# A change to a kernel

A Trainium2 kernel in raw Bass. Each change is traced through the code before it is run; then its result is given, and at the end why.

## The inputs

From the reference program:

~~~python
D_MODEL = 1024
BATCH = 1
SEQ = 1024
DEPTH = 2
DEC_BATCH = 8
DEC_SEQ = 4
PAST_LEN = 4096
PAGE_SIZE = 128
N_MIXERS = 2
HEAD_DIM = 64
A_HEADS = 12
A_KV_HEADS = 4
A_GROUP = A_HEADS // A_KV_HEADS
WINDOW = 128
BLOCK = 128
W_BUF = min(WINDOW, PAST_LEN)
B_WIDTH = 768
B_GROUPS = 4
B_GROUP_DIM = B_WIDTH // B_GROUPS
CHUNK = 128
X_HEADS = 4
X_WIDTH = X_HEADS * HEAD_DIM
N_MEM = 256
D_FF = 2816
CONV_W = 3
N_A = (DEPTH + 1) // 2
N_B = DEPTH // 2
A_Q = A_HEADS * HEAD_DIM
A_KV = A_KV_HEADS * HEAD_DIM
A_IN = A_Q + 2 * A_KV + X_WIDTH
A_OUT = A_Q + X_WIDTH
B_IN = 2 * B_WIDTH + X_WIDTH
B_OUT = B_WIDTH + X_WIDTH
EPS = 1e-6
NEG = -1e30
kernel_name = 'swa_sink_gmlp_chunk_memattn_convffn_step'
~~~

The reference program's inputs, by name, type and shape:

~~~text
x_prompt: float32 [1, 1024, 1024]
x_sample: float32 [8, 4, 1024]
cache_win_k: float32 [1, 8, 128, 4, 64]
cache_win_v: float32 [1, 8, 128, 4, 64]
cache_mem_k: float32 [2, 8, 256, 4, 64]
cache_mem_v: float32 [2, 8, 256, 4, 64]
state_conv: float32 [2, 8, 2, 2816]
mem_prompt: float32 [1, 256, 1024]
norm1_g: float32 [2, 1024]
norm2_g: float32 [2, 1024]
mem_norm_g: float32 [2, 1024]
w_in_a: float32 [1, 1024, 1536]
q_norm_a: float32 [1, 64]
k_norm_a: float32 [1, 64]
sinks_a: float32 [1, 12]
w_out_a: float32 [1, 1024, 1024]
w_in_b: float32 [1, 1024, 1792]
v_norm_b: float32 [1, 768]
w_s_b: float32 [1, 4, 128, 128]
b_s_b: float32 [1, 4, 128]
w_out_b: float32 [1, 1024, 1024]
w_mem_kv: float32 [2, 1024, 512]
xq_norm: float32 [2, 64]
xk_norm: float32 [2, 64]
w_ffn_in: float32 [2, 1024, 5632]
conv_w: float32 [2, 3, 2816]
conv_b: float32 [2, 2816]
w_down: float32 [2, 2816, 1024]
~~~

## The kernel

This version passes the check below. Parts that the changes do not touch are left out, as marked.

~~~python
from contextlib import ExitStack
import concourse.bass as bass
from concourse import mybir
F32 = mybir.dt.float32
F32R = mybir.dt.float32r
ACT = mybir.ActivationFunctionType
ALU = mybir.AluOpType
AX = mybir.AxisListType.X
P = 128
D_MODEL = 1024
KD = D_MODEL // P
SEQ = 1024
DEC_BATCH = 8
DEC_SEQ = 4
TS = DEC_BATCH * DEC_SEQ
T = TS + SEQ
NCH = 3
CH = T // NCH
BLOCK = 128
NB = SEQ // BLOCK
HD = 64
A_KV = 4
N_MEM = 256
# ... lines 24 to 28 left out
IN_A, IN_B, OUT_U = 12, 14, 8
FFN_UNITS = 3 * NF
R_INA = 0
R_OUTA = R_INA + IN_A
R_FFN = [R_OUTA + OUT_U, 0]
R_INB = R_FFN[0] + 2 * NF
R_OUTB = R_INB + IN_B
R_FFN[1] = R_OUTB + OUT_U
S_INA = N_MEMU
S_OUTA = S_INA + IN_A
S_FFN = [S_OUTA + OUT_U, 0]
S_INB = S_FFN[0] + FFN_UNITS
S_OUTB = S_INB + IN_B
S_FFN[1] = S_OUTB + OUT_U
N_STREAM = S_FFN[1] + FFN_UNITS
SEL_ALL = 10
ALL_ROW = 20
NSEL = 11
N_SSQ = (KD - 1) * NCH
RING = 4
KEYS_S = BLOCK + TS
def unit_tiles(layer):
# ... lines 51 to 73 stand in the diff
for _u in range(2, IN_A):
    FRONT.append(("in", _u))
    if _u < 6:
# ... lines 77 to 82 stand in the diff
    if layer == 0:
        out += [("swa", q, 2 * b) for q in range(6) for b in range(NB // 2)]
    return out
def item(layer, n):
    kind, q, b = item_pairs(layer)[n // 2]
    return kind, q, b + n % 2
def down_bank(q, last):
    return (3 + (q + 1) % 5) if not last else [0, 1, 2, 6, 7][q] if q < 5 else 3 + q % 5
# ... lines 91 to 108 left out
def hybrid_step(nc, d, o, slopes):
    ctx = ExitStack()
    with ctx:
        cursor = [(nc.sbuf_base + 31) // 32 * 32]
# ... lines 113 to 117 left out
        def put(name, shape, dt=F32):
            t = nc.alloc_sbuf_tensor_at(name, shape, dt, offset=cursor[0])
            cursor[0] += size(shape)
            return t
        def sem(name):
            return ctx.enter_context(nc.semaphore(name))
# ... lines 124 to 128 left out
        sel = put("sel", [P, NSEL, 32])
        gain = put("gain", [P, 6, KD])
        hgain = put("hgain", [P, 6])
        qgain = put("qgain", [P, 3])
        vgain = put("vgain", [P, 6])
        cols = put("cols", [P, 8])
# ... lines 135 to 140 left out
        state_in = put("state_in", [P, NF, 16])
        state_out_at = cursor[0]
# ... lines 143 to 151 stand in the diff
        h_at = cursor[0]
        h_hi = put("h_hi", [P, KD, T], F32R)
        h_lo = put("h_lo", [P, KD, T], F32R)
        r_at = cursor[0]
        cursor[0] = h_at
        s_k = put("s_k", [P, 2, DEC_BATCH, KEYS_S])
        s_v = put("s_v", [P, DEC_BATCH, 256])
        s_mk = [put("s_mk", [P, 2, DEC_BATCH, N_MEM])] * 2
# ... lines 160 to 163 left out
        assert cursor[0] <= r_at
        cursor[0] = r_at
        z = put("z", [P, IN_B, T])
        assert cursor[0] <= r_at + 50688 + 9216
        cursor[0] = r_at + size([P, IN_A, T])
        v_tok_at = cursor[0]
        v_tok = put("v_tok", [P, NB + 1, 256])
        sel_at = cursor[0]
        sel_t = put("sel_t", [3 * 32, NSEL, P])
# ... lines 173 to 178 stand in the diff
        mix_at = cursor[0]
        z_sq = put("z_sq", [P, 2, T])
        hole_at = cursor[0]
        mv_t = put("mv_t", [P, 4, N_MEM])
        mem_rb = put("mem_rb", [P, N_MEM])
        hole_end = cursor[0]
        cursor[0] = v_tok_at + size([P, NB + 1, 256]) - size([96, CH])
        rstd_hi = put("rstd_hi", [96, CH], F32R)
        assert cursor[0] <= sel_at
        cursor[0] = v_tok_at
        mem_x = put("mem_x", [P, KD, N_MEM])
        cursor[0] = r_at
# ... lines 191 to 194 left out
        cursor[0] = r_at + 8 * size([P, T])
        x_sq.append(put("x_sq1", [P, KD // 2, T]))
        assert cursor[0] <= r_at + IN_A * size([P, T])
        cursor[0] = r_at + 10 * size([P, T])
        mem_sq = put("mem_sq", [P, 2, N_MEM])
        mem_ssq = put("mem_ssq", [P, N_MEM])
        assert cursor[0] <= r_at + 11 * size([P, T])
        cursor[0] = r_at + 11 * size([P, T])
        mk_sq = put("mk_sq", [P, 4, N_MEM])
        cursor[0] = mix_at
        s_exp = put("s_exp", [P, RING, 2, 258])
        s_raw = put("s_raw", [P, 2, 2, 258])
        bias = put("bias", [P, 2, 2, 256])
# ... lines 208 to 211 left out
        stat = put("stat", [P, 4, 3, 2])
        end_a = cursor[0]
        cursor[0] = r_at + 10 * size([P, T])
        p_t = put("p_t", [P, 2, 2 * 2 * P])
        cursor[0] = keep_at
# ... lines 217 to 221 left out
        z_sq1 = put("z_sq1", [P, 2, T])
        cursor[0] = gate_at + 32
# ... lines 224 to 226 left out
        cursor[0] = gate_at
# ... lines 228 to 231 left out
        cursor[0] = end_b
# ... lines 233 to 235 left out
        cursor[0] = r_at
# ... lines 237 to 245 left out
        cursor[0] = top - (2 * size([P, T]) + size([P, 4, CH]) + 2 * size([P, CH]))
        assert cursor[0] >= mix_at, (cursor[0], mix_at)
        ssq = put("ssq", [P, T])
        sq_ring = put("sq_ring", [P, 4, CH])
        assert hole_at >= mix_at + size([P, 2, T]) and hole_end <= cursor[0]
        root = put("root", [96, CH])
        rstd_at = cursor[0]
        rstd = put("rstd", [96, CH])
        after_rstd = cursor[0]
        cursor[0] = rstd_at
        rstd_lo = put("rstd_lo", [96, CH], F32R)
        cursor[0] = after_rstd
        rb_at = cursor[0]
        assert stat_at >= rb_at and hole_end <= rstd_at - size([96, CH])
        rb = put("rb", [P, T])
        assert mix_at + size([P, 2, T]) <= rb_at and gate_at + size([P, 2, T]) <= rb_at
        assert end_a <= top and end_b <= top, (end_a, end_b, top)
        ps = ctx.enter_context(nc.psum_tensor("ps", [P, 8, 512], F32))
# ... lines 264 to 272 left out
        hi_cut = sem("hi_cut")
        prepped = sem("units_prepared")
        proj = sem("chunks_projected")
        freed = [sem(f"chunks_taken{s}") for s in range(2)]
        squared = sem("squares_written")
        squared_x = sem("x_squares_written")
        first_landed, first_hi, first_lo = sem("first_half_landed"), sem("first_half_high"), sem("first_half_low")
        first_scaled = sem("first_units_scaled")
        ssq_added = sem("squares_added")
# ... lines 282 to 287 stand in the diff
        h_cut = sem("h_high_parts")
        h_ready = sem("h_low_parts")
        outs = sem("outputs_written")
        state_stored = sem("conv_state_written")
# ... lines 292 to 299 stand in the diff
        mem_vd = sem("mem_v_taken")
        mem_ksq = sem("mem_k_squared")
        mem_proj, mem_taken = sem("mem_projected"), sem("mem_projections_taken")
        mx = []
# ... lines 304 to 306 left out
        for l in range(2):
            names = ("z_sq", "z_stat", "z_root", "z_rstd", "z_spread", "z_normed", "turned", "turned_taken",
# ... lines 309 to 328 left out
        def _(sp):
# ... lines 330 to 332 left out
            def load_x(j, ks, c):
                cs = slice(c * CH, (c + 1) * CH)
                sp.dma_start(x[:, ks, cs], d["x_t"][:, ks, cs]).then_inc(x_landed[j], 16)
            first = d["w"][S_INA + unit_tiles(0)[0]]
# ... lines 337 to 385 left out
        def _(pool):
# ... lines 387 to 414 left out
            def low_ffn(l):
# ... lines 416 to 424 left out
                    low_up(n + 8, (n0 + 8) % 2, 0)
                n = n0 + 6 * (NG - 1)
# ... lines 427 to 432 stand in the diff
                m = mx[l]
                pool.wait_ge(proj, 3 * ((R_INA + IN_A) if l == 0 else (R_INB + IN_B)))
                pool.memset(q_pad[:, :, :, :], 0.0).then_inc(m["qpad_zeroed"], 1)
                se, st = (s_exp, stat) if l == 0 else (s_exp1, stat1)
                ss = s_stat if l == 0 else s_stat1
                def make_bias(ij):
                    i, j = ij // 3, ij % 3
                    for half in range(2):
                        pool.tensor_scalar(bias[:, ij % 2, half, :], nd_p[:, :], float(slopes[6 * i + 3 * half + j]),
                                           1.0, ALU.mult, ALU.mult).then_inc(m["bias_made"], 1)
# ... lines 443 to 463 left out
                for it, (kind, q, b) in enumerate(item_pairs(l)):
                    normalise(2 * it)
                    normalise(2 * it + 1)
                    if l == 0 and it == 1:
                        pool.wait_ge(m["z_normed"], 30)
# ... lines 469 to 472 left out
                    if kind == "swa" and b == 0 and 1 <= q < 5:
                        pool.wait_ge(m["ready"], 2 * it)
# ... lines 475 to 480 stand in the diff
                    add_squares(2, range(N_SSQ))
                    low_pairs(S_INB + 2, IN_B // 2 - 1)
                    mg = mx[1]
# ... lines 484 to 493 left out
        def _(pe):
# ... lines 495 to 510 left out
            def unit(n, r, slot, w=None, early=None, after=None, cut=None, ws=None, inside=None):
                pe.wait_ge(prepped, n + 1)
                for c in range(NCH):
                    pe.wait_ge(freed[slot], 3 * r + c - 2)
                    if early is not None:
                        early(c)
                    if cut is not None:
                        chunk(slot, slot, c, CUT_ORDER[cut],
                              lambda k: pe.wait_ge(mx[cut]["o_done"], KD * c + CUT_ORDER[cut].index(k) + 1))
                    else:
                        landed = None
                        if w is not None:
                            landed = (lambda k: pe.wait_ge(h_ready, KD * NCH * w + KD * c + k + 1))
                        if inside is not None:
                            landed = (lambda k: inside(c, k))
# ... lines 526 to 553 stand in the diff
                    for c in range(NCH):
                        mm = pe.matmul(ps[32 * c:32 * c + 32, 7, 0:CH], sel[:, SEL_ALL, :],
                                       x_sq[k // 4][:, k % 4, c * CH:(c + 1) * CH], start=(k == 0), stop=(k == KD - 1),
                                       skip_group_check=True)
                if ks[-1] == KD - 1:
                    mm.then_inc(ssq_sum, 1)
            def mem_unit(n, r, u):
                l, bank = r // 4, 3 * ((u + 1) % 2) + r % 2
                pe.wait_ge(prepped, n + 1)
                if r % 2 == 0:
                    pe.wait_ge(freed[(u + 1) % 2], 3 * ((u + 1) // 2))
                landed = (lambda k: pe.wait_ge(mem_hr, KD * l + k + 1)) if r % 4 == 0 else None
                products(ps[:, bank, 0:N_MEM], lambda k: w_hi[:, n % 2, k * P:(k + 1) * P],
                         lambda k: w_lo[:, n % 2, k * P:(k + 1) * P], lambda k: hm_hi[:, k, :],
                         lambda k: hm_lo[:, k, :], range(KD), landed=landed).then_inc(mem_proj, 1)
# ... lines 569 to 580 stand in the diff
                        if q < 2 and k == 0:
# ... lines 582 to 591 left out
            def front_spreads():
                pe.wait_ge(consts2, 16)
                pe.wait_ge(recip, 1)
                pe.wait_ge(freed[1], 3)
                for c in range(NCH):
# ... lines 597 to 636 stand in the diff
                    pe.wait_ge(sel_cut, 1)
                    pe.wait_ge(mem_kn, 4)
                    pe.wait_ge(m["z_rstd"], 1)
                else:
                    pe.wait_ge(m["z_normed"], 2 * j)
                if j == 12:
                    pe.wait_ge(m["z_rstd"], 2)
                for part in (rstd_hi, rstd_lo):
                    for i in range(2 * j, 2 * j + 2):
                        t, c = NORM_ORDER[i] // NCH, NORM_ORDER[i] % NCH
                        rows = slice(32 * c, 32 * c + 32)
# ... lines 648 to 735 left out
            def gate(first_scores):
                m = mx[1]
                tiles = [("s", 0)] + [("p", b) for b in range(NB)]
                pe.wait_ge(m["masked"], 2)
# ... lines 740 to 746 stand in the diff
                        t0 = 0 if kind == "s" else TS + b * BLOCK
# ... lines 748 to 879 left out
            for l in range(2):
                m = mx[l]
                s0, r0, nu = (S_INA, R_INA, IN_A) if l == 0 else (S_INB, R_INB, IN_B)
                tiles = stat_tiles(l)
                if l == 0:
                    front()
                    for n, (kind, q) in enumerate(FRONT):
                        if n >= 2 and kind == "in":
                            def after(c):
                                if q == 2 and c == 0:
                                    front_spreads()
                                if q == 2 and c == 2:
                                    mem_stat()
                                for idx in STAT_AT.get((q, c), []):
                                    if idx == 8:
                                        pe.wait_ge(m["z_normed"], 24)
                                    mixer_stats(l, m, idx, idx in (0, 8), idx in (7, 9))
                                if (q, c) in MEM_AT:
                                    memory_step(MEM_AT[q, c])
                                if c == 2 and set_at(q, 3, 0) is not None:
                                    z_set(set_at(q, 3, 0))
                            def inside(c, k):
                                if set_at(q, c, k) is not None:
                                    z_set(set_at(q, c, k))
                            def early(c):
                                if 3 <= q <= 6 and c < 2:
                                    pe.wait_ge(mem_taken, 2 * (q - 3) + c + 1)
# ... lines 907 to 932 stand in the diff
                    unit(s0 + s, r0 // 2, s, cut=l if s == 0 else None)
                with pe.Fori(1, OUT_U // 2) as i:
                    for s in range(2):
                        unit(2 * i + s0 + s, i + r0 // 2, s)
                s0, r0 = S_FFN[l], R_FFN[l]
                first_units(2 * l + 1, s0, r0 // 2)
                def down_part(q, f, last):
# ... lines 940 to 974 left out
                def group(grp, last, first=False):
# ... lines 976 to 978 left out
                    early = None if first else (lambda c: pe.wait_ge(dn_added, prev - 4 + c))
# ... lines 980 to 994 left out
        def _(act):
            def scopy(out, in_):
                return act.activation(out, in_, ACT.Copy)
            def high_of_unit(n, slot, dst, free=None, turn=None):
                act.wait_ge(raw_landed[slot], 16 * (n // 2 + 1 if turn is None else turn))
                if free is not None:
                    act.wait_ge(*free)
                if turn is not None:
                    act.wait_ge(consts, 16 * NCONST)
                scopy(dst, raw[:, slot]).then_inc(hi_cut, 1)
            def high_up(n, r):
                high_of_unit(n, n % 2, w_hi[:, r % 2], (proj, 3 * (r - 1)) if r >= 2 else None)
            def square(w, e):
                oo, c = e // NCH, e % NCH
# ... lines 1009 to 1015 stand in the diff
                    if N_SSQ * (w - 1) + p >= 4:
# ... lines 1017 to 1035 stand in the diff
                cs = slice(c * CH, (c + 1) * CH)
                act.activation(h_hi[:, k, cs], x[:, k, cs], ACT.Copy, scale=gain[:, g_i, k:k + 1]) \
# ... lines 1038 to 1070 left out
            def mem_squares(ks):
                for k in ks:
                    if k >= 3:
                        act.wait_ge(mem_add, k - 2)
                    act.activation(mem_ssq[:, :] if k == 0 else mem_sq[:, k % 2, :], mem_x[:, k, :], ACT.Square) \
                        .then_inc(mem_sqd, 1)
# ... lines 1077 to 1083 stand in the diff
                if r == 5:
                    act.wait_ge(mem_taken, 6)
                    for t in range(4):
                        act.activation(mk_sq[:, t, :], mem_k[:, t, :], ACT.Square).then_inc(mem_ksq, 1)
                if r == 7:
                    act.wait_ge(mem_taken, 8)
                    act.dma_start(o["mem_v"], mv_t[:, :, :]).then_inc(mem_stored, 16)
                    act.dma_start(o["win_k_s"][:, 0:BLOCK - DEC_SEQ], d["cache_k"][:, DEC_SEQ:BLOCK]).then_inc(outs, 16)
# ... lines 1092 to 1100 stand in the diff
                    act.wait_ge(mem_vt, l + 1)
                    scopy(mem_v[:, l, :, :], ps[:, 7, :].rearrange("p (k f) -> p k f", k=2)).then_inc(mem_vd, 1)
                if u == 7:
                    act.wait_ge(mem_kn, 4)
                    act.dma_start(o["mem_k"], mem_k[:, :, :]).then_inc(outs, 16)
                    n_out[0] += 1
            def sample_step(l, step):
                m = mx[l]
# ... lines 1109 to 1215 left out
            def ffn(l):
# ... lines 1217 to 1250 left out
                def group(i, last, first=False):
# ... lines 1252 to 1268 left out
                    if not last:
                        up(i, 7, 5, 3)
                        up(i, 8, 6, 4)
                        tap2(f + 2, r + 2, 0, True)
                group(0, False, first=True)
# ... lines 1274 to 1279 stand in the diff
                nu, r0 = (IN_A, R_INA) if l == 0 else (IN_B, R_INB)
                zs = z_sq if l == 0 else z_sq1
                if l == 1:
                    norm_root(2, S_INB + 2, r0 + 2)
                    for name, t in (("ws_t", ws_t), ("ws4", ws4), ("bb", bb), ("bb4", bb4)):
                        act.dma_start(t[:, :, :], d[name]).then_inc(m["gate_in"], 16)
                for n, (kind, u) in enumerate(FRONT if l == 0 else [("in", v) for v in range(IN_B)]):
                    r = r0 + u
# ... lines 1288 to 1308 stand in the diff
                        act.wait_ge(freed[u % 2], 3 * (r // 2) + 3)
                    if l == 1 and t < 12 and u < IN_B - 1:
                        act.activation(z[:, t, :], z[:, t, :], ACT.Gelu).then_inc(m["gelud"], 1)
                    if t in tiles:
                        if l == 1 and t < 12:
                            act.wait_ge(m["gelud"], u - 1)
                        slot = u % 2
                        if l == 0 and u >= 2:
# ... lines 1317 to 1323 stand in the diff
                    if l == 0:
# ... lines 1325 to 1338 stand in the diff
                    n_out[0] += 2
                if l == 1:
                    for n in range(NB + 1):
# ... lines 1342 to 1345 left out
                        scopy(vn_tok[0:w, n % 2, :], banks(6 * (n % 2), 2, 768)[0:w]).then_inc(m["gate_taken"], 1)
# ... lines 1347 to 1355 left out
                s0, r0 = (S_OUTA, R_OUTA) if l == 0 else (S_OUTB, R_OUTB)
# ... lines 1357 to 1387 left out
            for c in range(NCH):
                cs = slice(c * CH, (c + 1) * CH)
# ... lines 1390 to 1397 left out
        def _(dve):
            TT, TSC, STT = dve.tensor_tensor, dve.tensor_scalar, dve.scalar_tensor_tensor
            def low_of_h(w, e):
                c, k = piece(e)
                g_i = (0, 2, 1, 3)[w]
                cs = slice(c * CH, (c + 1) * CH)
                dve.wait_ge(h_cut, KD * NCH * w + e + 1)
# ... lines 1405 to 1412 stand in the diff
                    STT(out=hm_lo[:, k, :], in0=mem_x[:, k, :], scalar=gain[:, 4 + l, k:k + 1],
                        in1=hm_hi[:, k, :].bitcast(F32), op0=ALU.mult, op1=ALU.subtract).then_inc(mem_hr, 1)
            def add_mem_squares():
                for k in range(1, KD):
                    dve.wait_ge(mem_sqd, k + 1)
                    if k >= 2:
                        dve.wait_ge(mem_add, k - 1)
# ... lines 1420 to 1426 stand in the diff
                dve.wait_ge(mem_proj, r + 1)
                dst = mem_k if q < 2 else mv_t
                TT(dst[:, 2 * l + q % 2, :], ps[:, 3 * ((u + 1) % 2) + r % 2, 0:N_MEM], mem_rb[:, :], ALU.mult) \
# ... lines 1430 to 1433 left out
            def take_first(q):
                u, c = FRONT_X[q]
                dve.wait_ge(proj, q + 1)
                dve.tensor_copy(z_sq[:, u, c * CH:(c + 1) * CH], ps[:, 3 * u + c, 0:CH]).then_inc(freed[u], 1)
# ... lines 1438 to 1447 left out
            for e in range(KD * NCH):
# ... lines 1449 to 1453 left out
                if e in X_LANDS:
                    dve.wait_ge(x_landed[X_LANDS.index(e)], 16)
# ... lines 1456 to 1463 left out
            TSC(nsink_p[:, :], sink_p[:, :], -1.0, None, ALU.mult).then_inc(neg, 1)
            TSC(nsink_s[:, :], sink_s[:, :], -1.0, None, ALU.mult).then_inc(neg, 1)
# ... lines 1466 to 1480 stand in the diff
                for i in range(2):
                    for half in range(2):
                        rows = slice(64 * half, 64 * half + 64)
                        at = (2 * i + half) * DEC_SEQ
                        ins = dve.tensor_copy(qv[rows, i, :, 0:4:3, at:at + DEC_SEQ],
                                              z[rows, tile(i), 0:TS].rearrange("p (c b t) -> p c b t", c=4, b=2))
                return ins
            def sample_step(l, step):
# ... lines 1489 to 1516 left out
                def outputs(tiles):
                    out = ps[:, 7, :].rearrange("p (t b r) -> p t b r", t=4, b=DEC_BATCH)
                    for t in tiles:
                        i = t // 3 if t < 6 else t - 6
                        for half in range(2):
                            rows = slice(64 * half, 64 * half + 64)
# ... lines 1523 to 1773 left out
            for l in range(2):
                m = mx[l]
                tiles = stat_tiles(l)
                nu, r0 = (IN_A, R_INA) if l == 0 else (IN_B, R_INB)
# ... lines 1778 to 1783 left out
                for n, (kind, u) in enumerate(FRONT if l == 0 else [("in", v) for v in range(IN_B)]):
# ... lines 1785 to 1794 left out
                    for c in range(NCH):
# ... lines 1796 to 1799 left out
                        dve.wait_ge(proj, 3 * (r0 + u) + c + 1)
                        if l == 1 and u == 0:
                            dve.wait_ge(rb_taken, NCH * 2 + c + 1)
                        cs = slice(c * CH, (c + 1) * CH)
                        TT(z[:, unit_tiles(l)[u], cs], ps[:, 3 * (u % 2) + c, 0:CH], rb[:, cs], ALU.mult) \
                            .then_inc(freed[u % 2], 1)
                        if l == 0 and u == 2 and c == 2:
                            mem_rstd_of_tokens()
# ... lines 1808 to 1834 stand in the diff
                        memory_step(u - 4)
                if l == 0:
                    dve.wait_ge(mem_stored, 16)
                if l == 1:
                    dve.wait_ge(m["z_normed"], 24)
                prompt_attention(l)
                r0 = R_OUTA if l == 0 else R_OUTB
                def add_out(i, s, c):
                    dve.wait_ge(proj, 6 * i + 3 * (r0 + s) + c + 1)
                    xx = x[:, bass.ds(2 * i + s, 1), c * CH:(c + 1) * CH].rearrange("p o t -> p (o t)")
                    TT(xx, xx, ps[:, 3 * s + c, 0:CH], ALU.add).then_inc(freed[s], 1)
# ... lines 1846 to 1899 left out
    tiles = lambda v: v.reshape(-1, P).T
    twice = lambda v: np.concatenate([v, v])
    gain = np.stack([tiles(a[n][l]) for n in ("norm1_g", "norm2_g", "mem_norm_g") for l in range(2)], 1)
    hgain = np.stack([twice(v) for v in (a["q_norm_a"][0], a["k_norm_a"][0], a["xq_norm"][0], a["xq_norm"][1],
                                         a["xk_norm"][0], a["xk_norm"][1])], 1)
# ... lines 1905 to 1908 left out
    cols = np.zeros((P, 8), f4)
# ... lines 1910 to 1915 left out
    sel = np.zeros((P, NSEL, 32), f4)
# ... lines 1917 to 1920 left out
    sel_t = np.tile(sel.transpose(2, 1, 0), (3, 1, 1))
# ... lines 1922 to 1942 left out
        "vgain": tiles(a["v_norm_b"][0]), "cols": cols,
# ... lines 1944 to 1976 left out
    outs = (
        y[TS:].reshape(1, SEQ, D_MODEL), y[:TS].reshape(DEC_BATCH, DEC_SEQ, D_MODEL),
        win(rows(g["win_k_p"])), win(rows(g["win_v_p"])),
        rows(g["chunk_p"]).reshape(1, 1, BLOCK, 768),
        mem(g["mem_k"]), mem(g["mem_v"]),
        state[:, 16:].reshape(2, 1, 2, D_FF),
# ... lines 1983 to 1987 left out
~~~

## The check

Each version is built for the chip and then run in the instruction-level simulator with its race detector on. The run must end, and the outputs must be finite and agree with the reference within bounds. A version can fail by a data race, a semaphore race, a deadlock, NaN or inf, wrong values, a read of memory that it has not written, or a refusal by the build. The simulator fills memory that was never written with NaN and refuses most reads of bytes that still belong to an earlier tile. The race detector takes semaphore waits and drains, with what follows from them, as order. Queue order serves between TensorE's matmuls and transposes, except in the row-tile case below; on another engine it does not order a compute instruction's write after an earlier compute instruction's read, whatever the distance. It also counts as data races, when nothing orders them, two engines on one PSUM bank and 32-partition quadrant, reads included; two matmuls from different row tiles of one tiling mode into one bank and quadrant; and two Pool instructions in which different Q7 cores both read or both write the same 16 partitions, the cores being counted from each operand's start partition. A wait on an engine's compute instruction covers its earlier compute instructions. Most reads of SBUF or PSUM bytes last written under another tensor's name are refused, padding included.

## Change 1, to the kernel above

~~~diff
--- before.py
+++ after.py
@@ -51,23 +51,15 @@
     return [8, 9, *range(8), 10, 11] if layer == 0 else [12, 13, *range(6, 12), *range(6)]
 def stat_tiles(layer):
     return unit_tiles(layer)[0:10 if layer == 0 else 8]
-def sel_of(layer, t):
-    return t if layer == 0 else SEL_ALL if t < 12 else t - 12
 NORM_ORDER = [*range(24, 30), *range(24)]
 STAT_AT = {(2, 2): [0], (3, 0): [1], (3, 2): [2], (4, 1): [3], (5, 1): [4], (6, 1): [5], (7, 1): [6], (8, 1): [7],
            (11, 0): [8, 9]}
-MEM_AT = {(6, 2): 2, (7, 0): 5, (7, 2): 3, (8, 0): 6, (8, 1): 4}
+MEM_AT = {(6, 2): 2, (7, 0): 5, (7, 2): 3, (8, 0): 6}
 SETS_AT = {9: [(0, 4), (1, 0), (1, 4), (2, 0), (2, 4), (3, 0)], 10: [(0, 4), (1, 0), (1, 4), (2, 0), (2, 4), (3, 0)],
            11: [(2, 4), (3, 0)]}
 def set_at(u, c, k):
     at = SETS_AT.get(u, [])
     return 6 * (u - 9) + at.index((c, k)) if (c, k) in at else None
-def spread_b(q):
-    parts = [6 * (i + 1) if i < NCH else 18 + i - NCH + 1 for i in range(9)]
-    s_i, for_tiles = (SEL_ALL, list(range(6, 12))) if q < NCH else (q // NCH - 1, [11 + q // NCH])
-    return s_i, q % NCH, 6 + q % 2, parts[q - 2] if q >= 2 else None, for_tiles
-def spreads_at(slot):
-    return [q for q in (slot, slot + 1) if q < 9] if slot % 2 == 0 else []
 def piece(e):
     return e // KD, e % KD
 FRONT = [("in", 0), ("in", 1)]
@@ -77,6 +69,10 @@
         FRONT += [("mem", 2 * (_u - 2)), ("mem", 2 * (_u - 2) + 1)]
 X_LANDS = [0, 2, 4, 8, 16]
 FRONT_RB = [6, 7, 5]
+NORM_BANK = [6, 7, 5]
+MEANS_AFTER = [1, 2, 9]
+def mean_bank(u, c):
+    return 6 + c if c < 2 else 3 * ((u + 1) % 2) + 2
 FRONT_X = [(0, 0), (1, 0), (0, 1), (1, 1), (0, 2), (1, 2)]
 def item_pairs(layer):
     out = [("mem", p, 2 * b) for p in range(2) for b in range(NB // 2)]
@@ -143,9 +139,9 @@
         state_out = put("state_out", [P, NF, 18])
         state_end = cursor[0]
         cursor[0] = state_at
-        mem_root_t = put("mem_root_t", [32, N_MEM])
-        cursor[0] = state_out_at
-        mem_rstd = put("mem_rstd", [32, N_MEM])
+        halves_a = put("halves_a", [P, P])
+        ones_a = put("ones_a", [P, P])
+        assert cursor[0] <= state_out_at
         cursor[0] = state_end
         mem_k = put("mem_k", [P, 4, N_MEM])
         mem_v = put("mem_v", [P, 2, 2, 256])
@@ -173,6 +169,9 @@
         keep_at = cursor[0]
         cursor[0] = sel_at
         sel_r = put("sel_r", [3 * 32, SEL_ALL, P], F32R)
+        cursor[0] = sel_at
+        halves = put("halves", [P, P])
+        ones = put("ones", [P, P])
         cursor[0] = keep_at
         nd_p = put("nd_p", [P, 2 * BLOCK])
         nd_s = put("nd_s", [P, KEYS_S])
@@ -282,6 +281,7 @@
         ssq_sum = sem("square_sums")
         rooted = sem("roots_written")
         recip = sem("rstd_written")
+        ones_made = sem("ones_made")
         sel_cut, z_hi = sem("sel_t_rounded"), sem("z_rstd_high_part")
         spread = sem("rstd_spread")
         rb_taken = sem("rstd_of_tokens_written")
@@ -292,8 +292,8 @@
         neg = sem("constants_derived")
         v_stored = sem("window_v_stored")
         n_out = [0]
-        mem_sqd, mem_add, mem_st, mem_root, mem_rs, mem_bc = (sem(f"mem_{n}") for n in
-            ("squared", "squares_added", "stat", "root", "rstd", "spread"))
+        mem_sqd, mem_add, mem_st, mem_root, mem_rs = (sem(f"mem_{n}") for n in
+            ("squared", "squares_added", "stat", "root", "rstd"))
         mem_hc, mem_hr = (sem(f"mem_h_{n}") for n in ("high", "ready"))
         mem_rbt, mem_stored = sem("mem_rstd_of_tokens_written"), sem("mem_v_stored")
         mem_kn, mem_vt = sem("mem_k_normed"), sem("mem_v_turned")
@@ -427,6 +427,15 @@
                 low_up(n + 3, (n + 3) % 2, 1)
                 low_down(n + 4, (n + 4) % 2, 0)
                 low_down(n + 5, (n + 5) % 2, 1)
+            def make_ones(full, halved, done):
+                pool.memset(full[:, :], 1.0).then_inc(ones_made, 1)
+                for i in range(2):
+                    for j in range(2):
+                        pool.wait_ge(ones_made, done + 2 * i + j + 1)
+                        pool.memset(halved[64 * i:64 * i + 64, 64 * j:64 * j + 64], 1.0 if i == j else 0.0) \
+                            .then_inc(ones_made, 1)
+                pool.wait_ge(ones_made, done + 5)
+            make_ones(ones_a, halves_a, 0)
             pool.wait_ge(prepped, S_OUTA)
             low_pairs(S_OUTA, 1)
             for l in range(2):
@@ -475,6 +484,8 @@
                         make_bias(q + 1)
                     sample_step(step_of(POOL_STEPS, l, it))
                 if l == 0:
+                    pool.wait_ge(m["z_spread"], 30)
+                    make_ones(ones, halves, 5)
                     low_out_and_add(1, S_OUTA, S_FFN[0])
                     low_ffn(0)
                     low_pairs(S_INB, 1)
@@ -526,28 +537,19 @@
                         chunk(slot, slot if ws is None else ws, c, range(KD), landed)
                     if after is not None:
                         after(c)
-            def norm_stat(w):
+            def norm_means(w):
+                pe.wait_ge(ones_made, 10)
                 pe.wait_ge(ssq_added, N_SSQ * w)
                 for c in range(NCH):
-                    mm = pe.matmul(ps[32 * c:32 * c + 32, 7, 0:CH], sel[:, SEL_ALL, :], ssq[:, c * CH:(c + 1) * CH],
-                                   start=True, stop=True)
-                mm.then_inc(ssq_sum, 1)
-            def norm_spread(w, c):
-                pe.wait_ge(recip, w + 1)
-                if c == 2:
-                    pe.wait_ge(rb_taken, NCH * w + 1)
-                pe.matmul(ps[:, 6 + c % 2, 0:CH], sel_t[32 * c:32 * c + 32, SEL_ALL, :], rstd[32 * c:32 * c + 32, :],
-                          start=True, stop=True).then_inc(spread, 1)
-            def first_units(w, n, r, early=None):
+                    pe.matmul(ps[:, NORM_BANK[c], 0:CH], ones[:, :], ssq[:, c * CH:(c + 1) * CH],
+                              start=True, stop=True).then_inc(ssq_sum, 1)
+            def first_units(w, n, r):
                 unit(n, r, 0, w=w)
-                norm_stat(w)
-                def after(c):
-                    if c == 0:
-                        norm_spread(w, 0)
-                        norm_spread(w, 1)
-                    if c == 1:
-                        norm_spread(w, 2)
-                unit(n + 1, r, 1, early=early, after=after)
+                norm_means(w)
+                def early(c):
+                    if c == 2:
+                        pe.wait_ge(rooted, NCH * w + 1)
+                unit(n + 1, r, 1, early=early)
             def x_squares(ks):
                 for k in ks:
                     pe.wait_ge(squared_x, k + 1)
@@ -569,12 +571,9 @@
             def mem_stat():
                 pe.wait_ge(rb_taken, 3)
                 pe.wait_ge(mem_add, KD - 1)
-                pe.matmul(ps[0:32, 7, 0:N_MEM], sel[:, SEL_ALL, :], mem_ssq[:, :], start=True, stop=True) \
+                pe.wait_ge(ones_made, 5)
+                pe.matmul(ps[:, 7, 0:N_MEM], ones_a[:, :], mem_ssq[:, :], start=True, stop=True) \
                     .then_inc(mem_st, 1)
-            def mem_spread():
-                pe.wait_ge(mem_rs, 1)
-                pe.matmul(ps[:, 7, 0:N_MEM], sel_t[0:32, SEL_ALL, :], mem_rstd[:, :], start=True, stop=True) \
-                    .then_inc(mem_bc, 1)
             def front():
                 for q, (u, c) in enumerate(FRONT_X):
                     def landed(k):
@@ -597,40 +596,41 @@
                     pe.matmul(ps[:, FRONT_RB[c], 0:CH], sel_t[32 * c:32 * c + 32, SEL_ALL, :],
                               rstd[32 * c:32 * c + 32, :], start=True, stop=True).then_inc(spread, 1)
             def memory_step(u):
-                if u == 2:
-                    pe.wait_ge(mem_ksq, 4)
-                    for t in range(4):
-                        mm = pe.matmul(ps[0:32, 7, 0:N_MEM], sel[:, t, :], mk_sq[:, t, :], start=(t == 0),
-                                       stop=(t == 3))
+                if u in (2, 3):
+                    if u == 2:
+                        pe.wait_ge(mem_ksq, 4)
+                    else:
+                        pe.wait_ge(mem_vd, 1)
+                    for t in range(2 * (u - 2), 2 * (u - 2) + 2):
+                        mm = pe.matmul(ps[:, 7, (t % 2) * N_MEM:(t % 2 + 1) * N_MEM], halves_a[:, :], mk_sq[:, t, :],
+                                       start=True, stop=True)
                     mm.then_inc(mem_st, 1)
-                if u in (3, 4):
-                    pe.wait_ge(mem_rs, 2)
-                    pe.wait_ge(sel_cut, 1)
-                    pe.wait_ge(mem_vd, u - 2)
-                    for t in range(2 * (u - 3), 2 * (u - 3) + 2):
-                        pe.matmul(ps[:, 7, (t % 2) * N_MEM:(t % 2 + 1) * N_MEM], sel_r[0:32, t, :].bitcast(F32), mem_rstd[:, :],
-                                  start=True, stop=True).then_inc(mem_bc, 1)
                 if u in (5, 6):
                     l = u - 5
-                    if u == 5:
-                        pe.wait_ge(mem_root, 2)
-                    else:
-                        pe.wait_ge(mem_kn, 2)
+                    pe.wait_ge(mem_root, u - 3)
                     for kc in range(2):
                         for t in range(2):
                             mm = pe.transpose(ps[:, 7, (kc * 2 + t) * P:(kc * 2 + t + 1) * P],
                                               mv_t[:, 2 * l + t, kc * P:(kc + 1) * P], ident[:, :])
                     mm.then_inc(mem_vt, 1)
             def mixer_stats(l, m, idx, first, last):
-                zs = z_sq if l == 0 else z_sq1
-                if l == 1 and idx == 2:
+                pe.wait_ge(m["z_sq"], idx + 1)
+                for c in range(NCH):
+                    mm = pe.matmul(ps[32 * c:32 * c + 32, 6, 0:CH], sel[:, stat_tiles(l)[idx], :],
+                                   z_sq[:, idx % 2, c * CH:(c + 1) * CH], start=first, stop=last, skip_group_check=True)
+                mm.then_inc(m["z_stat"], 1)
+            def mixer_means(idx, u, r):
+                m = mx[1]
+                if idx == 2:
                     pe.wait_ge(m["z_sq_added"], 5)
                 else:
                     pe.wait_ge(m["z_sq"], idx + 1)
+                pe.wait_ge(freed[(u + 1) % 2], 3 * ((r + 1) // 2))
                 for c in range(NCH):
-                    mm = pe.matmul(ps[32 * c:32 * c + 32, 6, 0:CH], sel[:, sel_of(l, stat_tiles(l)[idx]), :],
-                                   zs[:, idx % 2, c * CH:(c + 1) * CH], start=first, stop=last, skip_group_check=True)
-                mm.then_inc(m["z_stat"], 1)
+                    if idx > 0 and c < 2:
+                        pe.wait_ge(m["z_root"], NCH * (idx - 1) + c + 1)
+                    pe.matmul(ps[:, mean_bank(u, c), 0:CH], ones[:, :] if idx == 2 else halves[:, :],
+                              z_sq1[:, idx % 2, c * CH:(c + 1) * CH], start=True, stop=True).then_inc(m["z_stat"], 1)
             def z_set(j):
                 m = mx[0]
                 if j == 0:
@@ -740,7 +740,7 @@
                 pe.wait_ge(freed[0], 3 * ((R_INB + IN_B) // 2))
                 for n in range(NB + 2):
                     if n < 2:
-                        pe.wait_ge(m["z_normed"], 18 if n == 0 else 24)
+                        pe.wait_ge(m["z_normed"], 24)
                     if n < NB + 1:
                         kind, b = tiles[n]
                         w = TS if kind == "s" else BLOCK
@@ -907,26 +907,16 @@
                             unit(n, q // 2, q % 2, early=early, after=after, ws=n % 2, inside=inside)
                         elif n >= 2:
                             mem_unit(n, q, 2 + q // 2)
-                            if q == 0:
-                                mem_spread()
                 else:
                     first_units(2 * l, s0, r0 // 2)
+                    mixer_means(0, 1, r0 + 1)
                     for u in range(2, nu):
-                        def after(c):
-                            for q in spreads_at(NCH * (u - (IN_B - 3)) + c):
-                                s_i, cq, bank, need, _ = spread_b(q)
-                                pe.wait_ge(m["z_rstd"], 1)
-                                if need is not None:
-                                    pe.wait_ge(m["z_normed"], need)
-                                rows = slice(32 * cq, 32 * cq + 32)
-                                pe.matmul(ps[:, bank, 0:CH], sel_t[rows, s_i, :] if s_i == SEL_ALL else
-                                          sel_r[rows, s_i, :].bitcast(F32), rstd[rows, :], start=True,
-                                          stop=True).then_inc(m["z_spread"], 1)
-                        unit(s0 + u, (r0 + u) // 2, u % 2, after=after if u >= IN_B - 3 else None)
-                        if u in (2, 3):
-                            mixer_stats(l, m, u - 2, u - 2 == 0, False)
-                        if u == len(tiles) + 1:
-                            mixer_stats(l, m, 2, False, True)
+                        def early(c):
+                            if c == 2 and u - 1 in MEANS_AFTER:
+                                pe.wait_ge(m["z_root"], NCH * (MEANS_AFTER.index(u - 1) + 1))
+                        unit(s0 + u, (r0 + u) // 2, u % 2, early=early)
+                        if u in MEANS_AFTER:
+                            mixer_means(MEANS_AFTER.index(u), u, r0 + u)
                 prompt_attention(l)
                 s0, r0 = (S_OUTA, R_OUTA) if l == 0 else (S_OUTB, R_OUTB)
                 for s in range(2):
@@ -1009,7 +999,7 @@
                 src = x[:, oo, c * CH:(c + 1) * CH]
                 if oo == 0:
                     if w >= 1:
-                        act.wait_ge(ssq_sum, w)
+                        act.wait_ge(ssq_sum, NCH * (w - 1) + 1)
                     act.activation(ssq[:, c * CH:(c + 1) * CH], src, ACT.Square).then_inc(squared, 1)
                 else:
                     p = e - NCH
@@ -1017,19 +1007,21 @@
                         need = N_SSQ * (w - 1) + p - 3 if p >= 4 else N_SSQ * (w - 1)
                         act.wait_ge(ssq_added, need)
                     act.activation(sq_ring[:, p % 4], src, ACT.Square).then_inc(squared, 1)
-            def norm_root(w, n=None, r=None, beside=None):
-                act.wait_ge(ssq_sum, w + 1)
-                act.wait_ge(outs, 16 * n_out[0])
+            def front_root(beside):
+                act.wait_ge(ssq_sum, 1)
                 act.activation(root[:, :], ps[0:96, 7, 0:CH], ACT.Sqrt, bias=cols[0:96, 0:1],
                                scale=1.0 / D_MODEL).then_inc(rooted, 1)
-                if n is not None:
-                    high_up(n, r)
-                if beside is not None:
-                    beside()
+                beside()
                 for c in range(NCH):
-                    act.wait_ge(spread, NCH * w + c + 1)
-                    bank = FRONT_RB[c] if w == 0 else 6 + c % 2
-                    scopy(rb[:, c * CH:(c + 1) * CH], ps[:, bank, 0:CH]).then_inc(rb_taken, 1)
+                    act.wait_ge(spread, c + 1)
+                    scopy(rb[:, c * CH:(c + 1) * CH], ps[:, FRONT_RB[c], 0:CH]).then_inc(rb_taken, 1)
+            def norm_root(w, n, r):
+                act.wait_ge(outs, 16 * n_out[0])
+                for c in range(NCH):
+                    act.wait_ge(ssq_sum, NCH * (w - 1) + c + 2)
+                    act.activation(rb[:, c * CH:(c + 1) * CH], ps[:, NORM_BANK[c], 0:CH], ACT.Sqrt, bias=cols[:, 0:1],
+                                   scale=1.0 / D_MODEL).then_inc(rooted, 1)
+                high_up(n, r)
             def high_of_h(w, e):
                 c, k = piece(e)
                 g_i = (0, 2, 1, 3)[w]
@@ -1077,7 +1069,7 @@
             def beside_root():
                 high_front(3)
                 mem_squares(range(0, KD))
-            norm_root(0, beside=beside_root)
+            front_root(beside_root)
             def mem_part(n, r):
                 if r == 3:
                     high_of_mem(1)
@@ -1092,9 +1084,10 @@
                     act.dma_start(o["win_v_s"][:, 0:BLOCK - DEC_SEQ], d["cache_v"][:, DEC_SEQ:BLOCK]).then_inc(outs, 16)
                     n_out[0] += 2
             def memory_step(u):
-                if u == 2:
-                    act.wait_ge(mem_st, 2)
-                    act.activation(mem_root_t[:, :], ps[0:32, 7, 0:N_MEM], ACT.Sqrt, bias=cols[0:32, 0:1],
+                if u in (2, 3):
+                    act.wait_ge(mem_st, u)
+                    act.activation(mk_sq[:, 2 * (u - 2):2 * (u - 2) + 2, :],
+                                   ps[:, 7, :].rearrange("p (t n) -> p t n", t=2), ACT.Sqrt, bias=cols[:, 0:1],
                                    scale=1.0 / HD).then_inc(mem_root, 1)
                 if u in (5, 6):
                     l = u - 5
@@ -1274,6 +1267,12 @@
                 with act.Fori(1, NG - 1) as i:
                     group(i, False)
                 group(NG - 1, True)
+            def mixer_root(idx, u):
+                m = mx[1]
+                for c in range(NCH):
+                    act.wait_ge(m["z_stat"], NCH * idx + c + 1)
+                    act.activation(z_sq1[:, idx % 2, c * CH:(c + 1) * CH], ps[:, mean_bank(u, c), 0:CH], ACT.Sqrt,
+                                   bias=cols[:, 0:1], scale=1.0 / 768 if idx == 2 else 1.0 / HD).then_inc(m["z_root"], 1)
             for l in range(2):
                 m = mx[l]
                 tiles = stat_tiles(l)
@@ -1288,21 +1287,20 @@
                     if l == 0 and n >= 2:
                         if u == 2 and kind == "in":
                             act.wait_ge(mem_st, 1)
-                            act.activation(mem_root_t[:, :], ps[0:32, 7, 0:N_MEM], ACT.Sqrt, bias=cols[0:32, 0:1],
+                            act.activation(mem_rb[:, :], ps[:, 7, 0:N_MEM], ACT.Sqrt, bias=cols[:, 0:1],
                                            scale=1.0 / D_MODEL).then_inc(mem_root, 1)
                         if n + 2 < len(FRONT):
                             high_front(n + 2)
                         else:
                             high_up(S_INA + u + 2, r + 2)
-                        if u == 2 and kind == "in":
-                            act.wait_ge(mem_bc, 1)
-                            scopy(mem_rb[:, :], ps[:, 7, 0:N_MEM]).then_inc(mem_rbt, 1)
                     if l == 1 and u >= 1:
                         high_up(S_INB + u + 2, r + 2)
                     if kind == "mem":
                         mem_part(n, u)
                         continue
                     t = unit_tiles(l)[u]
+                    if l == 1 and u == 2:
+                        mixer_root(1, u)
                     if l == 0 and u < 2:
                         act.wait_ge(first_scaled, u + 1)
                     else:
@@ -1317,7 +1315,7 @@
                             act.wait_ge(m["z_stat"], u - 1)
                         if l == 1 and u >= 2:
                             slot = 0 if u == 2 else 1
-                            act.wait_ge(m["z_stat"], min(u - 1, 2))
+                            act.wait_ge(m["z_normed"], NCH if u == 2 else 2 * NCH)
                             if u >= 4:
                                 act.wait_ge(m["z_sq_added"], u - 3)
                         act.activation(zs[:, slot, :], z[:, t, :], ACT.Square).then_inc(m["z_sq"], 1)
@@ -1325,14 +1323,18 @@
                         if u == 5:
                             act.wait_ge(consts2, 16)
                             scopy(sel_r[:, :, :], sel_t[:, 0:SEL_ALL, :]).then_inc(sel_cut, 1)
-                        for step in {6: [2, 5], 7: [6], 9: [7]}.get(u, []):
+                        for step in {6: [2, 5], 7: [3, 6], 9: [7]}.get(u, []):
                             memory_step(step)
                         if u == 10:
                             act.wait_ge(m["z_rstd"], 1)
-                    if u in ((7, 10) if l == 0 else (9,)):
-                        act.wait_ge(m["z_stat"], 3 if l == 1 else 8 if u == 7 else 10)
+                    if l == 0 and u in (7, 10):
+                        act.wait_ge(m["z_stat"], 8 if u == 7 else 10)
                         act.activation(root[:, :], ps[0:96, 6, 0:CH], ACT.Sqrt, bias=cols[0:96, 0:1],
-                                       scale=cols[0:96, 1 + l:2 + l]).then_inc(m["z_root"], 1)
+                                       scale=1.0 / HD).then_inc(m["z_root"], 1)
+                    if l == 1 and u == 1:
+                        mixer_root(0, u)
+                    if l == 1 and u == 9:
+                        mixer_root(2, u)
                 if l == 0:
                     n_out[0] += 2 * DEC_BATCH + 1
                 else:
@@ -1405,8 +1407,14 @@
                 STT(out=h_lo[:, k, cs], in0=x[:, k, cs], scalar=gain[:, g_i, k:k + 1], in1=h_hi[:, k, cs].bitcast(F32),
                     op0=ALU.mult, op1=ALU.subtract).then_inc(h_ready, 1)
             def norm_rstd(w):
-                dve.wait_ge(rooted, w + 1)
-                dve.reciprocal(rstd[:, :], root[:, :]).then_inc(recip, 1)
+                if w == 0:
+                    dve.wait_ge(rooted, 1)
+                    dve.reciprocal(rstd[:, :], root[:, :]).then_inc(recip, 1)
+                    return
+                for c in range(NCH):
+                    cs = slice(c * CH, (c + 1) * CH)
+                    dve.wait_ge(rooted, NCH * (w - 1) + c + 2)
+                    dve.reciprocal(rb[:, cs], rb[:, cs]).then_inc(rb_taken, 1)
             def low_of_mem(l):
                 for k in range(KD):
                     dve.wait_ge(mem_hc, KD * l + k + 1)
@@ -1420,7 +1428,7 @@
                     TT(mem_ssq[:, :], mem_ssq[:, :], mem_sq[:, k % 2, :], ALU.add).then_inc(mem_add, 1)
             def mem_rstd_of_tokens():
                 dve.wait_ge(mem_root, 1)
-                dve.reciprocal(mem_rstd[:, :], mem_root_t[:, :]).then_inc(mem_rs, 1)
+                dve.reciprocal(mem_rb[:, :], mem_rb[:, :]).then_inc(mem_rbt, 1)
             def take_mem(r):
                 l, q, u = r // 4, r % 4, 2 + r // 2
                 dve.wait_ge(mem_rbt, 1)
@@ -1466,15 +1474,13 @@
             TSC(qgain[:, 0:1], hgain[:, 0:1], HD ** -0.5, None, ALU.mult).then_inc(neg, 1)
             TSC(qgain[:, 1:3], hgain[:, 2:4], HD ** -0.5, None, ALU.mult).then_inc(neg, 1)
             def memory_step(u):
-                if u == 2:
-                    dve.wait_ge(mem_root, 2)
-                    dve.reciprocal(mem_rstd[:, :], mem_root_t[:, :]).then_inc(mem_rs, 1)
-                if u in (3, 4):
-                    dve.wait_ge(mem_bc, 2 * (u - 3) + 3)
-                    for t in range(2 * (u - 3), 2 * (u - 3) + 2):
-                        STT(out=mem_k[:, t, :], in0=mem_k[:, t, :], scalar=hgain[:, 4 + t // 2:5 + t // 2],
-                            in1=ps[:, 7, (t % 2) * N_MEM:(t % 2 + 1) * N_MEM], op0=ALU.mult, op1=ALU.mult) \
-                            .then_inc(mem_kn, 1)
+                dve.wait_ge(mem_root, u)
+                two = slice(2 * (u - 2), 2 * (u - 2) + 2)
+                dve.reciprocal(mk_sq[:, two, :], mk_sq[:, two, :]).then_inc(mem_rs, 1)
+                dve.wait_ge(mem_rs, u - 1)
+                for t in range(2 * (u - 2), 2 * (u - 2) + 2):
+                    STT(out=mem_k[:, t, :], in0=mem_k[:, t, :], scalar=hgain[:, 4 + t // 2:5 + t // 2],
+                        in1=mk_sq[:, t, :], op0=ALU.mult, op1=ALU.mult).then_inc(mem_kn, 1)
             def fill(l, pad, tile):
                 m = mx[l]
                 qv = q_pad[:, pad].rearrange("p i (c u r) -> p i c u r", c=4, u=4)
@@ -1808,27 +1814,30 @@
                         if l == 0 and set_at(u, c + 1, 0) is not None:
                             z_norm(set_at(u, c + 1, 0))
                         if l == 0 and (u, c) == (8, 1):
-                            memory_step(4)
                             z_rstd_parts(0)
                         if l == 0 and (u, c) == (11, 0):
                             z_rstd_parts(1)
-                        if l == 1 and u >= IN_B - 3:
-                            for q in spreads_at(NCH * (u - (IN_B - 3)) + c):
-                                _, cq, bank, _, for_tiles = spread_b(q)
-                                dve.wait_ge(m["z_spread"], q + 1)
-                                for t in for_tiles:
-                                    zz = z[:, t, cq * CH:(cq + 1) * CH]
-                                    g_c = vgain[:, t - 6:t - 5] if t < 12 else qgain[:, 2:3]
-                                    STT(out=zz, in0=zz, scalar=g_c, in1=ps[:, bank, 0:CH], op0=ALU.mult,
-                                        op1=ALU.mult).then_inc(m["z_normed"], 1)
+                        if l == 1 and u == MEANS_AFTER[2] + 1:
+                            for t in range(6, 12):
+                                STT(out=z[:, t, cs], in0=z[:, t, cs], scalar=vgain[:, t - 6:t - 5], in1=z_sq1[:, 0, cs],
+                                    op0=ALU.mult, op1=ALU.mult).then_inc(m["z_normed"], 1)
                     if l == 1 and 4 <= u < 9:
                         dve.wait_ge(m["z_sq"], u)
                         if u >= 5:
                             dve.wait_ge(m["z_sq_added"], u - 4)
                         TT(z_sq1[:, 0, :], z_sq1[:, 0, :], z_sq1[:, 1, :], ALU.add).then_inc(m["z_sq_added"], 1)
-                    if l == 1 and u == IN_B - 4:
-                        dve.wait_ge(m["z_root"], 1)
-                        dve.reciprocal(rstd[:, :], root[:, :]).then_inc(m["z_rstd"], 1)
+                    if l == 1 and u in MEANS_AFTER:
+                        idx = MEANS_AFTER.index(u)
+                        for c in range(NCH):
+                            cs = slice(c * CH, (c + 1) * CH)
+                            dve.wait_ge(m["z_root"], NCH * idx + c + 1)
+                            dve.reciprocal(z_sq1[:, idx % 2, cs], z_sq1[:, idx % 2, cs]).then_inc(m["z_rstd"], 1)
+                        dve.wait_ge(m["z_rstd"], NCH * idx + NCH)
+                        if idx < 2:
+                            for c in range(NCH):
+                                cs = slice(c * CH, (c + 1) * CH)
+                                STT(out=z[:, 12 + idx, cs], in0=z[:, 12 + idx, cs], scalar=qgain[:, 2:3],
+                                    in1=z_sq1[:, idx, cs], op0=ALU.mult, op1=ALU.mult).then_inc(m["z_normed"], 1)
                     if l == 0 and 2 <= n < len(FRONT) - 2:
                         low_front(n + 2)
                     if l == 0 and u in (6, 7):
~~~

### Trace

1. Hunks in order.
   - Selector helpers and `spread_b` go. `MEM_AT` loses step 4. `NORM_BANK=[6,7,5]`, `MEANS_AFTER=[1,2,9]` and `mean_bank` arrive.
   - `halves_a`/`ones_a` sit at `state_at`; `halves`/`ones` sit at `sel_at`. Semaphore `ones_made` is new, `mem_bc` is gone.
   - Pool gains `make_ones`, called twice.
   - PE: `norm_means`, `first_units`, `mem_stat`, `memory_step`, `mixer_means`, the gate wait (now 24) and the layer-1 loop.
   - ACT: square wait, `front_root`, `norm_root`, memory steps, `mixer_root`.
   - DVE: in-place reciprocals on `rb`, `mem_rb`, `mk_sq`, `z_sq1`, and new STT placements.

2. Space. `halves_a` and `ones_a` take 1024 bytes per partition at `state_at`. `state_in` is `[P, NF, 16]`; `assert cursor[0] <= state_out_at` needs NF of at least 16, and 2816/128 = 22 gives 1408 bytes. `halves`/`ones` take 1024 of the 5632 bytes of `sel_t`. Layer 1's `z` spans 14*4224 = 59136, while `sel_at` is at 50688+9216 = 59904, so `z` stays clear of it.

3. `make_ones`. With done=0, the full memset gives 1. The quarter memsets wait for 1, 2, 3, 4 and end at 5; with done=5 the final value is 10. Every Pool memset is separated by a wait, so the Q7 cores are ordered. Start partitions 0 and 64 are legal. `mem_stat` waits for 5, and `norm_means` waits for 10.

4. Does the second call overwrite `sel_r` while PE still reads it? `pool.wait_ge(m["z_spread"], 30)` matches ten tiles by three chunks. The increment line is left out. Old layer-1 code counted one `z_spread` per matmul, and `z_set` handles two items per set over `NORM_ORDER`'s 30, which fits. Layer 1 no longer reads the selectors in any printed line. All 128 rows of `ones` are written under that name.

5. Memory token norm. PE writes bank 7, columns 0:256, after `rb_taken` 3. ACT writes Sqrt to `mem_rb` after `mem_st` 1. DVE reciprocates after `mem_root` 1, giving `mem_rbt` 1, for which `take_mem` waits. PE's next write to bank 7 waits for `mem_ksq` 4, an ACT instruction later than that Sqrt. The read of bank 7 is covered.

6. Memory K norm, in PE order:
   - Step 2 at (6,2), `mem_st` 2.
   - Step 5 at (7,0), waits `mem_root` 2.
   - Step 3 at (7,2), waits `mem_vd` 1, `mem_st` 3.
   - Step 6 at (8,0), waits `mem_root` 3.
   ACT runs [2,5] at u=6 and [3,6] at u=7, the same sequence, so no cycle. DVE runs step 2 after u=6 and step 3 after u=7; `mem_rs` reaches 1 and 2, matching `u - 1`. The second matmul's start clears bank bits but not data, per the Trainium skill's PSUM page, so both halves survive.

7. Is bank 7's last read, ACT's second `mem_v` copy, ordered before `z_set(0)`? The removed step 4 carried `mem_vd` 2. `z_set(0)` waits for `z_rstd` 1, which comes from `z_rstd_parts` after ACT's root at u=7, issued after step 6. A wait on an ACT compute instruction covers its earlier compute ones, so the loss is made good, provided the unprinted `z_rstd_parts` waits for that root as its data require.

8. `mk_sq` occupies tile 11 of `z`, and DVE itself now reads it late. DVE queue order does not protect the write of `z[:,11]` at u=11. PE's `pe.wait_ge(mem_kn, 4)` in `z_set(0)`, during unit 9, precedes the `proj` counts DVE awaits for unit 11. The write after read is closed that way.

9. Is `state_in`'s DMA ordered after the reads of `halves_a`? Its wait is left out, so nothing can be read from it. The printed region previously held `mem_root_t` in the same bytes.

10. Token norms, w=1. `ssq_sum` goes 1 to 4 and ACT waits for 2, 3, 4. `rooted` goes to 4 = `NCH*w+1`, awaited before chunk 2 of the second unit, which writes bank 5. Banks 6 and 7 are covered by the same wait. Could bank 5 still be read when `norm_means` writes it? For w=1 and w=3, `ssq_added` follows squares of the final x, which follow DVE's bank-5 `add_out`. For w=2 the FFN reads are mostly unprinted, but down results depend on them. `square` waits for 1, then 4, then 7: each is exactly the previous norm complete.

11. `rb` is written by ACT, then reciprocated by DVE after `rooted`; `rb_taken` becomes 4..6, 7..9, 10..12. Layer 1 u=0 waits for 6+c+1, correct. FFN consumers are not printed.

12. Layer-1 means. `R_INB` = 20+44 = 64.
    - idx 0 after u=1: banks 6, 7, 2; `freed[0]` at 3*33 = 99, which is unit 0 fully taken.
    - idx 1 after u=2: bank 5, `freed[1]` 99, unit 1 taken.
    - idx 2 after u=9: bank 2, `freed[0]` 111, unit 8 taken.
    The following unit waits for `z_root` 3, 6, 9 before chunk 2. Banks 6 and 7 wait for 1,2 and then 4,5.

13. Deadlock around u=1 and u=2? ACT at u=1 first does `high_up` for unit 3, squares, then waits for `z_stat` 3; PE needs only `z_sq` 1 and `freed` 99. At u=2 ACT's `high_up` waits for unit 2, whose chunk 2 needs `z_root` 3, already issued. `mixer_root(1)` comes before ACT's square, and PE needs `z_sq` 2. Progress continues.

14. `z_sq1` lifetimes. ACT's square at u=2 waits for `z_normed` 3, at u=3 for 6. Slot 0 accumulates five adds by u=8; PE waits for `z_sq_added` 5. Six squares plus `ones` give 768 terms, scale 1/768; heads use `halves` and 1/64. DVE waits for `z_rstd` 9 before the STTs at u=10: 6+18 = 24, matching the gate. Pool's later `proj` wait implies `freed` counts from unit 11, past those STTs.

15. Weighing. The new counts, banks and values agree. The riskiest new access is DVE's late read of `mk_sq` under `z[:,11]`, closed by `pe.wait_ge(mem_kn, 4)`. Residual risk lies in the unprinted `state_in` load and FFN waits. The forecast is that it will pass.

Verdict before the run: it passes the check (chance of passing: 77 in 100).

### Result

The version passed the check. It also gave the right result on a Trainium2 chip.

## Why change 1 passed

A near version failed with a data race:

~~~text
RaceCondition: Serialization hazard (Pool instruction with Q7 core 0 writing SBUF partitions 64-79 then Pool instruction with Q7 core 4 writing SBUF partitions 64-79): the earlier instruction is Pool instruction #164 and engine Pool is only synchronized with Pool instructions through #163 when the current instruction issues; two Q7 cores both reading, or both writing, the same 16 SBUF partitions at the same time can corrupt data and hang the Pool engine (seen on trn2 hardware). Make the Pool engine wait for the earlier instruction's completion before it issues the current one.
Earlier instruction:
[cut]
~~~

From that version to this one:

~~~diff
--- before.py
+++ after.py
@@ -435,4 +435,5 @@
                         pool.memset(halved[64 * i:64 * i + 64, 64 * j:64 * j + 64], 1.0 if i == j else 0.0) \
                             .then_inc(ones_made, 1)
+                pool.wait_ge(ones_made, done + 5)
             make_ones(ones_a, halves_a, 0)
             pool.wait_ge(prepped, S_OUTA)
~~~

The easiest break is at the end of `make_ones`. Its last quarter memset, `halved[64:128, 64:128]`, starts at partition 64, so by the settled count core 0 writes partitions 64-79. A following Pool instruction that starts at partition 0 has core 4 write those same partitions.

Inside the function, each quarter memset is preceded by `pool.wait_ge(ones_made, done + 2 * i + j + 1)`. These waits reach `done + 4` and leave the last memset uncovered. After the second call, only `pool.wait_ge(ones_made, done + 5)` orders it before whatever Pool issues next.

The near version lacks exactly that line. Its message fits: core 0, then core 4, both writing 64-79, with Pool synchronized only through #163 while #164 is the earlier instruction. So #164 is likely the last quarter memset. The message as cut names neither the tensor nor the call, but #164 is too late for the first call, so the next instruction is in `low_out_and_add` after the second.

After the first call, `pool.wait_ge(prepped, S_OUTA)` does not wait on the memset's semaphore, but it covers that memset through DVE, ACT and PE, which waits for `ones_made` 5 in `mem_stat`. The deciding rule is in the check and the message: two Q7 cores may not write the same 16 partitions unordered. The Trainium skill's GPSIMD page adds that consecutive Pool instructions are no barrier between cores. The hazard is real on trn2; the near version on a chip was not run.

The trace in hindsight. The forecast was right. Step 3 bears on the deciding place: its values 1 to 5 and 10 recount correctly, and its words "Every Pool memset is separated by a wait" hold. It never took up the next Pool instruction after the last memset, nor named `pool.wait_ge(ones_made, done + 5)` as its guard. Step 15 ranked DVE's late `mk_sq` read as riskiest instead.



Steps 4, 7, 9, 10 and 11 rested partly on left-out lines: the `z_spread` increment, `z_rstd_parts`, the `state_in` load and the FFN. The pass shows that the checker found no fault there in this version; it does not show which hidden line orders each.

To carry over. When a change adds Pool instructions on operands that start at partition 64, check for a wait or an explicit drain that covers the last one before the next Pool instruction that starts elsewhere, not only for waits between the added ones.
